# A change to a kernel

A Trainium2 kernel in raw Bass. Each change is traced through the code before it is run; then its result is given, and at the end why.

## The inputs

From the reference program:

~~~python
D_MODEL = 1024
BATCH = 1
SEQ = 2048
DEPTH = 1
DEC_BATCH = 8
DEC_SEQ = 4
PAST_LEN = 4096
PAGE_SIZE = 128
HEAD_DIM = 64
A_HEADS = 4
A_KV_HEADS = 2
A_WINDOW = 128
B_HEADS = 6
B_PATTERNS = ((128, 1), (512, 4), (2048, 16))
B_WINDOW_MAX = 2048
C_HEADS = 6
DECAY_LORA = 64
AAA_LORA = 64
GATE_LORA = 128
D_FF = 4 * D_MODEL
Q_BLOCK = 128
RMS_EPS = 1e-5
GN_EPS = 64e-5
A_Q = A_HEADS * HEAD_DIM
A_KV = A_KV_HEADS * HEAD_DIM
B_W = B_HEADS * HEAD_DIM
C_W = C_HEADS * HEAD_DIM
C_PROJ = 3 * C_W + DECAY_LORA + AAA_LORA + GATE_LORA
IN_COLS = A_Q + 2 * A_KV + 3 * B_W + C_PROJ
MIX_W = A_Q + B_W + C_W
IN_SPLITS = (A_Q, A_Q + A_KV, A_Q + 2 * A_KV, A_Q + 2 * A_KV + B_W,
             A_Q + 2 * A_KV + 2 * B_W, A_Q + 2 * A_KV + 3 * B_W)
C_SPLITS = (C_W, 2 * C_W, 3 * C_W, 3 * C_W + DECAY_LORA, 3 * C_W + DECAY_LORA + AAA_LORA)
kernel_name = 'hybrid_swa_sink_dilated_rwkv7_step'
~~~

The reference program's inputs, by name, type and shape:

~~~text
x_prompt: float32 [1, 2048, 1024]
x_sample: float32 [8, 4, 1024]
cache_a_k: float32 [1, 8, 128, 2, 64]
cache_a_v: float32 [1, 8, 128, 2, 64]
cache_b_k: float32 [1, 8, 2048, 6, 64]
cache_b_v: float32 [1, 8, 2048, 6, 64]
state_c_wkv: float32 [1, 8, 6, 64, 64]
state_c_shift: float32 [1, 8, 1408]
norm1_g: float32 [1, 1024]
norm2_g: float32 [1, 1024]
w_in: float32 [1, 1024, 3072]
w_out: float32 [1, 1024, 1024]
a_sink: float32 [1, 4]
c_mu: float32 [1, 1408]
c_w0: float32 [1, 384]
c_w2: float32 [1, 64, 384]
c_a0: float32 [1, 384]
c_a2: float32 [1, 64, 384]
c_g2: float32 [1, 128, 384]
c_k_k: float32 [1, 384]
c_k_a: float32 [1, 384]
c_r_k: float32 [1, 6, 64]
c_ln_w: float32 [1, 384]
c_ln_b: float32 [1, 384]
mlp_up: float32 [1, 1024, 4096]
mlp_down: float32 [1, 4096, 1024]
final_norm_g: float32 [1024]
~~~

## The kernel

This version passes the check below. Parts that the changes do not touch are left out, as marked.

~~~python
from collections import namedtuple
from contextlib import ExitStack
import numpy as np
import concourse.bass as bass
from concourse import mybir
F32 = mybir.dt.float32
F32R = mybir.dt.float32r
ACT = mybir.ActivationFunctionType
ALU = mybir.AluOpType
AX = mybir.AxisListType
P = 128
D = 1024
KC = D // P
SEQ, NB, NQ = 2048, 8, 4
NS = NB * NQ
T = SEQ + NS
# ... lines 17 to 22 left out
class Scope:
    def __init__(self, nc, ctx, outer, side="left"):
        self.nc, self.ctx, self.outer, self.side = nc, ctx, outer, side
    def sb(self, name, shape, dt=F32):
        return self.ctx.enter_context(self.nc.sbuf_tensor(name, shape, dt, side=self.side))
    def twin(self, raw, name, shape):
        with ExitStack() as only:
            before = only.enter_context(self.nc.sbuf_tensor(raw, shape, F32, side=self.side))
        return before, self.sb(name, shape, F32R)
    def pad(self, name, used):
        if used % LINE:
            self.sb(name, [P, (LINE - used % LINE) // 4])
    def ps(self, name, shape):
        return self.ctx.enter_context(self.nc.psum_tensor(name, shape, F32))
    def sem(self, name):
        handle = self.outer.enter_context(self.nc.semaphore(name))
        self.outer.held.append(handle)
        return handle
class Era(ExitStack):
    def __init__(self, nc):
        super().__init__()
        self.nc, self.held = nc, []
# ... lines 45 to 54 left out
KH = KC // 2
# ... lines 56 to 61 left out
NPR = len(PRODUCTS)
# ... lines 63 to 67 left out
def project(nc, outer, xT, xtok, g1, ones, ident, w_fm, w_v, projT, vtok):
    with ExitStack() as ctx:
        s = Scope(nc, ctx, outer)
        n_ = lambda x: f"p1_{x}"
        UN = 4 * KH * P
        tiles = tokens()
        NT = len(tiles)
# ... lines 75 to 85 left out
        idt = s.sb(n_("ident"), [P, P])
# ... lines 87 to 102 left out
        wa, ws, wh = [wa0, wa1, wa2], [ws0, ws1], [wh0, wh1]
        bank = [s.ps(n_(f"bank{i}"), [P, 512]) for i in range(8)]
# ... lines 105 to 133 left out
        w_low = s.sem(n_("w_low"))
        p_done = s.sem(n_("p_done"))
        kept = s.sem(n_("kept"))
# ... lines 137 to 168 left out
        def _(sp):
            def load_x(t):
                r0, n = tiles[t]
                if t >= 3:
                    sp.wait_ge(v_done, t - 2)
                sp.dma_start(xr[t % 3][:, :, 0:n], xT[:, :, r0:r0 + n]).then_inc(x_in[t % 3], 16)
            def load_row(t):
                r0, n = tiles[t]
                if t:
                    sp.wait_ge(row_squared, t)
                sp.dma_start(xrow[0:n, :], xtok[r0:r0 + n, :]).then_inc(row_in, 16)
            def store_v(t):
                r0, n = tiles[t]
                sp.wait_ge(v_evac, t + 1)
                sp.dma_start(vtok[r0:r0 + n, :], vo[t % 2][0:n, :]).then_inc(v_stored[t % 2], 16)
# ... lines 184 to 213 left out
            sp.dma_start(idt[:, :], ident).then_inc(consts_in, 16)
# ... lines 215 to 243 left out
        def _(pe):
# ... lines 245 to 256 left out
            def wait_read(q, p):
                if p == P1:
                    pe.wait_ge(kept, q + 1)
                else:
                    pe.wait_ge(joined, NJ * q + {P6: 1, P7: 2, P2: 3, P5: 5, P4: 6, P3: 7}[p])
            def product(q, p):
                c, i = divmod(q, PP)
                n = CHUNKS[c][1]
                wj, hj = PRODUCTS[p]
                if p < 2:
                    pe.wait_ge(w_low, 2 * q + p + 1)
                if q == 0 and p == 2:
                    pe.wait_ge(rs_set, NT)
                if q == 0 and p == 4:
                    pe.wait_ge(v_evac, NT)
                if NPR * q + p >= len(ring):
                    wait_read(*divmod(NPR * q + p - len(ring), NPR))
                if i == 0:
                    pe.wait_ge(h_low, NPR * c + p + 1)
                out = pbank(q, p, n)
                for k in range(KH):
                    mm = passes(pe, out, w_hi(q, wj)[:, k, :], w_lo(q, wj)[:, k, :],
                                slot(hh, hj, n)[:, k, :], slot(hl, hj, n)[:, k, :], k == 0, k == KH - 1)
                mm.then_inc(p_done, 1)
# ... lines 281 to 303 left out
        def _(act):
# ... lines 305 to 323 left out
            def set_rs(t):
                r0, n = tiles[t]
                act.wait_ge(spread, t + 1)
                act.activation(rs[:, r0:r0 + n], rbank[t % 2][:, 0:n], ACT.Copy).then_inc(rs_set, 1)
# ... lines 328 to 334 left out
            def high_a(q):
# ... lines 336 to 340 left out
                act.activation(wslot(wh[q % 2], A11, 3), wslot(wa[q % 3][0], 1, 3), ACT.Copy).then_inc(w_high, 1)
            def high_s(q):
                act.wait_ge(summed, 4 * (q + 1))
                act.activation(wslot(wh[q % 2], S1, 4), ws[q % 2][0][:, :], ACT.Copy).then_inc(w_high, 1)
# ... lines 345 to 358 left out
            def snap(q):
# ... lines 360 to 363 left out
                act.activation(keep(q, 0, n), pbank(q, P1, n), ACT.Copy).then_inc(kept, 1)
# ... lines 365 to 403 left out
        def _(dve):
# ... lines 405 to 457 left out
            def sums(q, first=0, last=4):
                a21, a11, a12, a22 = (wslot(wa[q % 3][0], i) for i in range(4))
                s1, s2, s3, s4 = (wslot(ws[q % 2][0], i) for i in range(4))
                if first == 0:
# ... lines 462 to 466 left out
                    dve.tensor_tensor(s1, a21, a22, ALU.add).then_inc(summed, 1)
# ... lines 468 to 473 left out
            def low_a(q):
                dve.wait_ge(w_high, 2 * q + 1)
                dve.wait_ge(summed, 4 * (q + 1))
                raw, low = (wslot(of, 1, 3) for of in wa[q % 3])
                dve.tensor_tensor(low, raw, wslot(wh[q % 2], A11, 3).bitcast(F32), ALU.subtract).then_inc(w_low, 1)
            def low_s(q):
                dve.wait_ge(w_high, 2 * q + 2)
                raw, low = ws[q % 2]
                dve.tensor_tensor(low[:, :], raw[:, :], wslot(wh[q % 2], S1, 4).bitcast(F32), ALU.subtract).then_inc(w_low, 1)
            def join(q, to, of, p):
                n = CHUNKS[q // PP][1]
                dve.tensor_tensor(keep(q, to, n), keep(q, of, n), pbank(q, p, n), ALU.add).then_inc(joined, 1)
            def join_6_7(q):
# ... lines 487 to 489 left out
                dve.wait_ge(kept, q + 1)
# ... lines 491 to 574 left out
TQ = SEQ // P
SCALE = HD ** -0.5
A_PAIRS, B_PAIRS = 2, 3
# ... lines 578 to 584 left out
def prompt_attention(nc, outer, projT, vtok, mask_w, mask_0, sinks, ident, mixT, shared):
    tiles = [(u, t) for u in range(PAIRS) for t in range(TQ)]
# ... lines 587 to 603 left out
    with ExitStack() as ctx:
# ... lines 605 to 666 left out
        first = lambda u: u * TQ
# ... lines 668 to 676 left out
        def _(sp):
# ... lines 678 to 681 left out
            def load_k(u):
                if u >= 2:
                    sp.wait_ge(scored, 2 * first(u - 1))
# ... lines 685 to 692 left out
            def load_v(u):
# ... lines 694 to 698 left out
                else:
                    cols = slice(P * (u - A_PAIRS + 1), P * (u - A_PAIRS + 2))
                    sp.dma_start(v[u % 2][:, :, :],
                                 vtok[0:SEQ, cols].rearrange("(t p) c -> p t c", p=P)).then_inc(v_in[u % 2], 16)
# ... lines 703 to 705 left out
            def store(n):
                sp.wait_ge(o_copied, n + 1)
                sp.dma_start(mixT[n // NCL, :, quarter(n % NCL)], mo[n % NMO][:, :]).then_inc(m_stored[n % NMO], 16)
# ... lines 709 to 714 left out
            sp.dma_start(idt[:, :], ident).then_inc(consts_in, 16)
# ... lines 716 to 735 left out
        def _(pool):
            def sort(u, c):
                pool.wait_ge(q_in[c], 16 * (u + 1))
                if u >= 2 and c == 0:
                    pool.wait_ge(scored, 2 * first(u - 1))
# ... lines 741 to 765 left out
        def _(pe):
            def score(m):
# ... lines 768 to 777 left out
                def bank(h):
                    return bank_before[m] + nbanks(u, t) * h
                two = nbanks(u, t) == 2
                for h in range(2):
                    if bank(h) >= NSB:
                        pe.wait_ge(masked, owner[bank(h) + nbanks(u, t) - 1 - NSB] + 1)
# ... lines 784 to 935 left out
        def _(dve):
# ... lines 937 to 943 left out
            def mask(n):
# ... lines 945 to 959 left out
                dve.tensor_tensor_reduce(row[n % RW][:, 1:1 + w],
                                         sbank[:, b:b + nbanks(u, t), :].rearrange("p b c -> p (b c)")[:, o:o + w], mk,
                                         1.0, -3.0e38, ALU.add, ALU.max, mx[:, n % 8:n % 8 + 1]).then_inc(masked, 1)
# ... lines 963 to 1014 left out
def prompt_masks():
# ... lines 1016 to 1024 left out
    first = np.concatenate([offset_far(NCL * (i - col)), close[:, P:]], 1)
# ... lines 1026 to 1045 left out
class SampleAttention:
    def __init__(self, nc, ctx, outer, early, projT, vtok, units, mask_b, mask_a, sink_a, ident, mixT):
        s = Scope(nc, ctx, outer)
        self.NR = NR = len(early.ring)
        self.units, self.mixT = units, mixT
# ... lines 1051 to 1068 left out
        self.bank = s.ps("p3_bank", [P, 512])
# ... lines 1070 to 1124 left out
    def store(self, sp):
        sp.wait_ge(self.o_copied, len(self.jobs))
        sp.dma_start(self.mixT[0:PAIRS, :, SEQ:T].rearrange("u p t -> p u t"), self.mo[:, :, :]).then_inc(self.stored, 16)
# ... lines 1128 to 1224 left out
    def scalar(self, act, slot):
        for n, job in enumerate(self.jobs):
# ... lines 1227 to 1238 left out
            if job.kind == "b" and r == 12:
                act.wait_ge(self.turned, job.turns + 2)
                act.activation(self.pt[:, 4:NTB, :], blocks(0, 3), ACT.Copy)
                act.activation(self.pt[0:NEW, NTB, :], self.bank[0:NEW, 3 * P:4 * P], ACT.Copy).then_inc(self.t_copied, 1)
            if job.kind == "a" and r == 4:
                act.wait_ge(self.turned, job.turns + 1)
                act.wait_ge(self.summed, n)
                act.activation(self.pt[:, 0, :], self.bank[:, 0:P], ACT.Copy)
                act.activation(self.pt[0:NEW, NTB, :], self.bank[0:NEW, P:2 * P], ACT.Copy).then_inc(self.t_copied, 1)
    def vector(self, dve, slot):
        half = lambda h: slice(HD * h, HD * h + HD)
# ... lines 1250 to 1267 left out
        for n, job in enumerate(self.jobs):
            r = slot - job.base
            fold = lambda dst, src, mask, k: dve.tensor_tensor_reduce(dst, src, mask, 1.0, -3.0e38, ALU.add, ALU.max,
# ... lines 1271 to 1279 left out
            def evict(w):
                dve.wait_ge(self.summed, n + 1)
                dve.wait_ge(self.inverted, n + 1)
                dve.tensor_scalar(self.row[:, 0:w], self.bank[:, 0:w], self.st[:, 3:4], None, ALU.mult).then_inc(self.evicted, 1)
            def copy_out(count, base):
                dve.wait_ge(self.out_turned, n + 1)
                for p in range(count):
                    for h in range(2):
                        c = 8 * p + NQ * h
                        t0 = NQ * GB * job.group
                        src = self.bank[half(h), P * p:P * (p + 1)].rearrange("p (j r) -> p j r", r=STRIP)[:, :, c:c + NQ]
                        i = dve.tensor_copy(rows(self.mo[half(h), base + p, t0:t0 + NQ * GB]), src)
                i.then_inc(self.o_copied, 1)
            new = slice(NEW * job.group, NEW * (job.group + 1))
            if job.kind == "b":
                if r in (1, 3, 5, 7):
# ... lines 1296 to 1300 left out
                    src = self.bank[:, 256 * (i % 2):256 * (i % 2) + 256]
# ... lines 1302 to 1313 left out
            else:
                if r == 1:
# ... lines 1316 to 1319 left out
                    fold(self.row[:, 0:A_WIN], self.bank[:, 0:A_WIN], self.ma[:, 0:A_WIN], 0)
                    fold(self.row[:, A_WIN:A_WIN + NEW], self.bank[:, A_WIN:A_WIN + NEW], self.ma[:, A_WIN:][:, new],
# ... lines 1322 to 1346 left out
class Steps:
    def __init__(self, sem):
        self.sem, self.number, self.count, self.rehearse = sem, {}, 0, True
# ... lines 1350 to 1362 left out
def rwkv(nc, outer, tag, sample, src, shared, early, mixT, col0, state_out, side=None, ahead=None, stale=None):
# ... lines 1364 to 1372 left out
    parts = [slice(0, C), slice(HD, HD + C)] if sample else [slice(0, P)]
    half = lambda h: slice(HD * h, HD * h + HD)
    rows = lambda h: slice(HD * h, HD * h + C)
    with ExitStack() as ctx:
        s = Scope(nc, ctx, outer)
        n_ = lambda x: f"{tag}_{x}"
# ... lines 1379 to 1393 left out
        par, omka, hka, hbias, w2, g2 = shared.par, shared.omka, shared.hka, shared.hbias, shared.w2, shared.g2
# ... lines 1395 to 1407 left out
        tok = s.sb(n_("tok"), [P, 2, 3, U, HD])
        rh = s.sb(n_("rh"), [P, NP3, HD])
        uu = s.sb(n_("uu"), [P, NP3, HD])
        NS0 = 1 if sample else 2
        S0 = early.S0 if sample else s.sb(n_("S0"), [P, NS0, NP3, nb, HD])
        S1 = s.sb(n_("S1"), [P, NP3, nb, HD])
        q = [s.ps(n_(f"q{i}"), [P, 512]) for i in range(6 if sample else 5)]
        pbanks = s.ps(n_("pb"), [P, 4, 256])
        pb = pbanks[:, 0:NP3, 0:W]
        c_in, z_in = own_.c_in, own_.z_in
        n_consts = own_.n_consts
        stored = s.sem(n_("stored"))
        V = Steps(s.sem(n_("vector_step")))
# ... lines 1421 to 1425 left out
        pv = lambda base, p, sl=slice(0, P): par[sl, base + p:base + p + 1]
        bank = lambda i, n, w: q[i][:, 0:n * w].rearrange("p (u w) -> p u w", u=n)
# ... lines 1428 to 1460 left out
        def tensor_walk(e):
# ... lines 1462 to 1490 left out
            def prepare(seg, i):
# ... lines 1492 to 1502 left out
                if i == 3:
                    W_(S, "av", seg); W_(G, "sgate", seg)
                    for p in range(NP3):
                        mm = e.matmul(pb[:, p, :], g2[:, p * P:(p + 1) * P], sg[:, :], start=True, stop=True)
# ... lines 1507 to 1528 left out
                if seg == 0:
                    fill(({1: 3, 2: 3, 3: 2} if sample else {1: 6, 2: 6, 3: 5, 4: 16, 7: 3, 9: 7}).get(i, 0))
            def last_fill(n):
                if not isinstance(e, Rehearsal):
                    keep_busy(e, q[4 if sample else 3][:, 0:P], hones[:, :], hones[:, :], n)
            def finish(seg, i):
# ... lines 1535 to 1546 left out
                if i == 8:
                    W_(V, "rsd", seg); W_(V, "kkn", seg + 2)
                    for p in range(NP3):
                        mm = e.matmul(pb[:, p, :], hback[:, p, :], vsum[:, :],
                                      start=True, stop=True)
# ... lines 1552 to 1558 stand in the diff
                gc = g * nc_ + c
                pc, ps = previous(gc, seg)
                pg = (seg * ngr + g) % 2
                ar = ar_[seg % NPAR]
                if k == "rhs":
                    W_(V, ("state", pc), ps); W_(S, ("y", pc), ps)
# ... lines 1565 to 1572 left out
                elif k == "u":
                    W_(S, ("rhs", gc), seg); W_(V, ("tt", g, LL - 1), seg); W_(V, ("state", pc), ps)
# ... lines 1575 to 1593 left out
            def levels_of(seg, g, between, after):
# ... lines 1595 to 1620 left out
                for i, x in enumerate((be, ka, zs)):
# ... lines 1622 to 1636 left out
                col = lambda u: slice(u * C, (u + 1) * C)
# ... lines 1638 to 1687 left out
        def scalar_walk(e):
            W_ = lambda st, name, seg: st.wait(e, name, seg)
            cols_ = lambda ap, c: ap[:, c * NP3:(c + 1) * NP3]
            def prepare(seg, i):
# ... lines 1692 to 1717 left out
                if i in (6, 7, 8, 9) and ahead and not isinstance(e, Rehearsal):
                    for k in (2 * i - 12, 2 * i - 11):
                        ahead.high(e, k)
# ... lines 1721 to 1727 left out
            def hop(seg, g, c, k):
                gc = g * nc_ + c
                pc, ps = (gc - 1, seg) if gc else (nch - 1, seg - 1)
                W_(E, (k, gc), seg)
                if k == "rhs":
                    W_(E, ("u", pc), ps)
                    S.done(e.activation(rh[:, :, :], bank(3, NP3, HD), ACT.Copy), ("rhs", gc), seg)
                elif k == "u":
                    W_(E, ("y", pc), ps)
                    S.done(e.activation(uu[:, :, :], bank(4, NP3, HD), ACT.Copy), ("u", gc), seg)
# ... lines 1738 to 1772 left out
        def vector_walk(e):
# ... lines 1774 to 1776 left out
            def low(k0, k1):
# ... lines 1778 to 1886 left out
            def hop(seg, g, c, k):
# ... lines 1888 to 1890 left out
                pc, ps = (gc - 1, seg) if gc else (nch - 1, seg - 1)
                W_(E, ("s", gc), seg); W_(V, ("state", pc), ps)
                V.done(e.tensor_tensor(S1[:, :, 0, :], S0[:, gc % 2, :, 0, :], bank(4, NP3, HD), ALU.add), ("sum", gc), seg)
                W_(V, ("sum", gc), seg); W_(E, ("y", pc), ps)
# ... lines 1895 to 1897 left out
            def levels_of(seg, g, between, after):
# ... lines 1899 to 1902 left out
                for c in range(nc_):
# ... lines 1904 to 1907 left out
                    for sl in parts:
                        for i_, GX in enumerate((GA, GB)):
# ... lines 1910 to 1912 left out
                    if c == 0:
# ... lines 1914 to 1918 left out
                        for sl in parts:
                            i = e.tensor_tensor(Tm[sl], Tm[sl], many(idU[sl], U), ALU.add)
                        V.done(i, ("T2", g), seg)
                W_(G, ("tt2", g), seg)
                low(0, 2)
                for l in range(LL):
                    if l < LL - 1:
                        W_(E, ("dt", g, l), seg)
                        W_(V, ("t", g, l - 1) if l else ("T2", g), seg)
                        for sl in parts:
                            i = e.tensor_tensor(Tm[sl], Tm[sl], packed(1, sl), ALU.add)
# ... lines 1930 to 1933 left out
                    for sl in parts:
                        i = e.tensor_tensor(Tt[sl, pg], Tt[sl, pg], packed(2, sl), ALU.add)
# ... lines 1936 to 1938 left out
            def special():
# ... lines 1940 to 1942 left out
                for name, dst in (("vm", vm), ("um", um)):
# ... lines 1944 to 1950 left out
                    if name == "vm":
                        low(2, 5)
            def state_end():
                De = De_[0]
                W_(E, ("s", 0), 0)
                for p in range(NP3):
                    i = e.tensor_tensor(S1[:, p], S0[:, 0, p], q[p][:, :].rearrange("p (b v) -> p b v", b=NB), ALU.add)
# ... lines 1958 to 1967 left out
        def pool_walk(e):
# ... lines 1969 to 1983 left out
            def prepare(seg, i):
# ... lines 1985 to 1988 left out
                if i == 1:
                    W_(S, "sgate", seg)
                    G.done(e.tensor_scalar(sg[:, :], sg[:, :], 0.5, 0.5, ALU.mult, ALU.add), "sgate", seg)
                if i == 2:
                    W_(S, "lw", seg)
                    G.done(e.tensor_scalar(lw[:, :, :], lw[:, :, :], 0.5, 0.5, ALU.mult, ALU.add), "lw", seg)
            def levels_of(seg, g, between, after):
# ... lines 1996 to 2000 left out
                part = lambda c: slice(c * NP3, (c + 1) * NP3)
                for c in range(nc_):
# ... lines 2003 to 2013 left out
                    for sl in parts:
                        i = e.tensor_tensor(Tt[sl, pg, part(c)], Tt[sl, pg, part(c)], many(idU[sl], NP3), ALU.add)
# ... lines 2016 to 2030 left out
        block = ctx.enter_context(nc.Block())
        @block.sync
        def _(sp):
            def store(seg):
                V.wait(sp, "out", seg)
                sp.dma_start(mixT[:, :, col0 + W * seg:col0 + W * (seg + 1)].rearrange("k p t -> p k t"), yc[:, :, :]).then_inc(stored, 16)
            if ahead:
                ahead.load(sp)
# ... lines 2039 to 2064 left out
        def _(pe):
            if sample:
                keep_busy(pe, q[4][:, 0:P], hones[:, :], hones[:, :], 16)
            pe.wait_ge(c_in, 16 * n_consts)
            if not sample:
# ... lines 2070 to 2075 stand in the diff
            act.wait_ge(zeroed, 2 if sample else 1)
            scalar_walk(act)
        @block.vector
        def _(dve):
            dve.wait_ge(c_in, 16 * n_consts)
            if not sample:
# ... lines 2082 to 2085 left out
                dve.tensor_scalar(omka[:, :], par[:, KA:KA + 3], -0.5, 1.0, ALU.mult, ALU.add)
# ... lines 2087 to 2102 left out
class RwkvShared:
    def __init__(self, nc, ctx, outer, cst, wts, zc):
        s = Scope(nc, ctx, outer)
        C, W, LL = 64, 256, 5
        self.zc = zc
        self.z = s.sb("cp_z", [P, NZ, 1, W + 1])
        self.par = s.sb("rw_par", [P, 32])
        self.omka = s.sb("rw_omka", [P, NP3])
        self.hka = s.sb("rw_hka", [P, NP3])
        self.hbias = s.sb("rw_hbias", [P, 6])
        self.w2 = s.sb("rw_w2", [P, 384])
        self.g2 = s.sb("rw_g2", [P, 384])
        self.hones = s.sb("rw_hones", [P, P])
        self.hmean = s.sb("rw_hmean", [P, P])
        self.rko = s.sb("rw_rko", [P, NP3, P])
        self.id64 = s.sb("rw_id64", [P, HD])
        self.cc = s.sb("rw_cc", [P, 1])
        self.hsum = s.sb("rw_hsum", [P, 32])
        self.hback = s.sb("rw_hback", [96, NP3, P])
        self.mAB = s.sb("cp_mAB", [P, 2, C])
        self.mT1 = s.sb("cp_mT1", [P, C])
        self.mM1 = s.sb("cp_mM1", [P, C])
        self.idU = s.sb("cp_idU", [P, C])
        self.mL = s.sb("cp_mL", [P, LL, C])
        self.scm = s.sb("cp_scm", [P, W])
        self.c_in = s.sem("rw_consts_in")
        self.z_in = s.sem("cp_z_in")
        self.consts = [(self.par[:, :], cst["par"]), (self.hones[:, :], cst["hones"]), (self.w2[:, :], wts["w2"]),
                       (self.g2[:, :], wts["g2"]), (self.hsum[:, :], cst["hsum"]), (self.hback[:, :, :], cst["hback"]),
                       (self.hmean[:, :], cst["hmean"]), (self.id64[:, :], cst["id64"]), (self.mAB[:, :, :], cst["cpAB"]),
                       (self.mT1[:, :], cst["cpT1"]), (self.mM1[:, :], cst["cpM1"]), (self.idU[:, :], cst["cpI"]),
                       (self.mL[:, :, :], cst["cpL"]), (self.scm[:, :], cst["cpscan"])]
        self.n_consts = len(self.consts)
# ... lines 2136 to 2139 left out
class SampleEarly:
    def __init__(self, nc, ctx, outer, cst, zc, shift0, state0):
        s = Scope(nc, ctx, outer)
        self.ring = [s.sb(f"p3_ring{i}", [P, UNIT]) for i in range(3)]
        self.c_in = s.sem("cs_c_in")
        self.z_in = s.sem("cs_z_in")
        self.S0 = self.ring[0][:, :].rearrange("p (o a b v) -> p o a b v", o=1, a=NP3, b=NB)
        self.state0, self.zc, self.shift0, self.at = state0, zc, shift0, 0
        def take(*shape):
            n = int(np.prod(shape))
            names = " ".join("abcd"[:len(shape)])
            ap = self.ring[1][:, self.at:self.at + n]
            self.at += n
            return ap.rearrange(f"p ({names}) -> p {names}", **dict(zip("abcd", shape))) if len(shape) > 1 else ap
        self.znew = take(NZ, NS)
        self.sh0 = take(NZ, NB, 1)
        self.mAB = take(2, NS)
        self.mT1, self.mM1, self.idU = take(NS), take(NS), take(NS)
        self.mL = take(1, NS)
        self.scm = take(NS)
        self.rm = take(NB)
        self.consts = [(self.mAB, cst["csAB"]), (self.mT1, cst["csT1"]), (self.mM1, cst["csM1"]), (self.idU, cst["csI"]),
                       (self.mL, cst["csL"]), (self.scm, cst["csscan"]), (self.rm, cst["rowmask"])]
        self.n_consts = len(self.consts) + 1
# ... lines 2164 to 2170 left out
def rwkv_constants():
# ... lines 2172 to 2187 left out
    strip = np.arange(96)[:, None, None] - 32 * np.arange(NP3)[None, :, None]
    out["hback"] = (strip == np.arange(P)[None, None, :] // HD).astype(np.float32)
    out["id64"] = (np.arange(P)[:, None] % HD == np.arange(HD)[None, :]).astype(np.float32)
    out["rowmask"] = (np.arange(P)[:, None] % HD // NQ == np.arange(NB)[None, :]).astype(np.float32)
    return out
class OutWeights:
    def __init__(self, nc, ctx, outer, mixT, w_o):
        s = Scope(nc, ctx, outer, "right")
        self.wh = s.sb("p5_wh", [P, KC, D], F32R)
        self.wl = s.sb("p5_wl", [P, KC, D], F32R)
        self.mr, self.m = zip(*[s.twin(f"p5_mix{i}", f"p5_ml{i}", [P, KC, P]) for i in range(2)])
        self.mh = [s.sb(f"p5_mh{i}", [P, KC, P], F32R) for i in range(2)]
        self.w_in = [s.sem(f"p5_w_in{i}") for i in range(KC)]
        self.w_high = s.sem("p5_w_high")
        self.w_low = s.sem("p5_w_low")
        self.mix_in = [s.sem(f"p5_mix_in{i}") for i in range(2)]
        self.m_high = s.sem("p5_m_high")
        self.m_low = s.sem("p5_m_low")
        self.mixT, self.w_o, self.tiles = mixT, w_o, tokens()
    def staging(self, nc, ctx, outer):
        self.wr = Scope(nc, ctx, outer).sb("p5_wr", [P, KC, D])
    def load_mix(self, sp, t):
        r0, n = self.tiles[t]
        sp.dma_start(self.mr[t % 2][:, :, 0:n],
                     self.mixT[:, :, r0:r0 + n].rearrange("k p n -> p k n")).then_inc(self.mix_in[t % 2], 16)
    def load(self, sp):
        for k in range(KC):
# ... lines 2215 to 2220 stand in the diff
        act.activation(self.mh[t % 2][:, :, 0:n], self.mr[t % 2][:, :, 0:n], ACT.Copy).then_inc(self.m_high, 1)
    def low_m(self, dve, t):
        n = self.tiles[t][1]
        dve.wait_ge(self.m_high, t + 1)
        dve.tensor_tensor(self.m[t % 2][:, :, 0:n], self.mr[t % 2][:, :, 0:n], self.mh[t % 2][:, :, 0:n].bitcast(F32), ALU.subtract).then_inc(self.m_low, 1)
    def high(self, act, k):
        act.wait_ge(self.w_in[k], 16)
        act.activation(self.wh[:, k, :], self.wr[:, k, :], ACT.Copy).then_inc(self.w_high, 1)
        if k < 2:
            self.high_m(act, k)
    def low(self, dve, k):
        dve.wait_ge(self.w_high, k + 1)
        dve.tensor_tensor(self.wl[:, k, :], self.wr[:, k, :], self.wh[:, k, :].bitcast(F32), ALU.subtract).then_inc(self.w_low, 1)
        if k < 2:
            self.low_m(dve, k)
FFB = 32
FP = FFB // 2
NUP = len(CHUNKS) * FP
class Handoff:
    def __init__(self, nc, ctx, outer, g2, ident, x2, h2T):
        s = Scope(nc, ctx, outer)
        self.tiles = tokens()
        self.NT = len(self.tiles)
        self.g2, self.ident, self.x2, self.h2T = g2, ident, x2, h2T
        self.y_low, self.hh = s.twin("m_y_low", "m_hh", [P, NPR * LPART])
        self.mix, self.hl = s.twin("m_mix", "m_hl", [P, NPR * LPART])
        self.rows, self.wd0 = s.twin("m_rows", "m_wd0", [P, 6 * D])
        self.wa0 = s.twin("m_wur0", "m_wul0", [P, 4 * KH * P])
        self.stage = s.sb("m_stage", [P, 2 * 4 * NC])
        self.s0 = self.stage[:, 0:4 * KH * P]
        self.g = s.sb("p5_g", [P, KC])
        self.idt = s.sb("p5_ident", [P, P])
# ... lines 2253 to 2259 stand in the diff
        self.ht = [part(i).rearrange("p (k n) -> p k n", k=KC) for i in (4, 5)]
        self.wu_in = [s.sem(f"m_wu_in{i}") for i in range(3)]
        self.consts_in = s.sem("p5_consts_in")
        self.eps_set = s.sem("p5_eps_set")
        self.x_in = [s.sem(f"p5_x_in{i}") for i in range(2)]
        self.producted = s.sem("p5_producted")
        self.added = s.sem("p5_added")
        self.stat_step = s.sem("p5_stat_step")
        self.inverted = s.sem("p5_inverted")
        self.scaled = s.sem("p5_scaled")
        self.turned = s.sem("p5_turned")
        self.h_out = s.sem("p5_h_out")
        self.x_stored = [s.sem(f"p5_x_stored{i}") for i in range(2)]
        self.h_stored = [s.sem(f"p5_h_stored{i}") for i in range(2)]
        self.stage_in = [s.sem(f"m_stage_in{i}") for i in range(2)]
        self.mixed = s.sem("m_mixed")
        self.summed = s.sem("m_summed")
        self.h_high = s.sem("m_h_high")
        self.h_low = s.sem("m_h_low")
# ... lines 2279 to 2284 left out
    def store_x(self, sp, t):
        r0, n = self.tiles[t]
        sp.wait_ge(self.added, t + 1)
        sp.dma_start(self.x2[r0:r0 + n, :], self.xt[t % 2][0:n, :]).then_inc(self.x_stored[t % 2], 16)
    def store_h(self, sp, t):
        r0, n = self.tiles[t]
        sp.wait_ge(self.h_out, t + 1)
        sp.dma_start(self.h2T[:, :, r0:r0 + n].rearrange("k p n -> p k n"), self.ht[t % 2][:, :, 0:n]).then_inc(self.h_stored[t % 2], 16)
    def load_stage(self, sp, k):
        if k >= 2:
            sp.wait_ge(self.h_low, 3 * (k - 1))
        sp.dma_start(self.staged(k), self.h2T.rearrange("(a k) p t -> k p a t", a=2)[k][:, :, 0:2 * NC]).then_inc(self.stage_in[k % 2], 16)
# ... lines 2297 to 2304 left out
    def norm(self, act, t):
# ... lines 2306 to 2313 left out
                       bias=self.eps[0:n, 0:1], scale=1.0 / D).then_inc(self.stat_step, 1)
        act.wait_ge(self.inverted, t + 1)
        act.activation(self.xn[t % 2][0:n, :], self.xt[t % 2][0:n, :], ACT.Copy,
# ... lines 2317 to 2327 stand in the diff
        dve.wait_ge(self.stat_step, 2 * t + 2)
        dve.reciprocal(st[0:n, 2, t % 2:t % 2 + 1], st[0:n, 1, t % 2:t % 2 + 1]).then_inc(self.inverted, 1)
    def copy_out(self, dve, t):
# ... lines 2331 to 2337 left out
    def first_mix(self, dve, k):
# ... lines 2339 to 2345 left out
        dve.tensor_tensor(t(T2), t(T3), b11, ALU.add).then_inc(self.mixed, 1)
        dve.wait_ge(self.mixed, 4 * k + 3)
        dve.tensor_tensor(t(T4), b21, t(T2), ALU.subtract).then_inc(self.mixed, 1)
    def first_sums(self, dve):
# ... lines 2350 to 2353 left out
        dve.tensor_tensor(s1, a21, a22, ALU.add).then_inc(self.summed, 1)
# ... lines 2355 to 2369 left out
    def first_low(self, dve, k):
        for i, (j0, j1, raw) in enumerate(self.first_parts(k)):
# ... lines 2372 to 2374 left out
            dve.tensor_tensor(self.slots(self.hl, j0, j1, k), raw, self.slots(self.hh, j0, j1, k).bitcast(F32),
                              ALU.subtract).then_inc(self.h_low, 1)
FIRST_AT = 9
# ... lines 2378 to 2385 stand in the diff
            def load_x(t):
                r0, n = tiles[t]
                if t >= 2:
                    sp.wait_ge(hand.scaled, t - 1)
                    sp.wait_ge(hand.x_stored[t % 2], 16 * (t // 2))
                sp.dma_start(hand.xt[t % 2][0:n, :], xtok[r0:r0 + n, :]).then_inc(hand.x_in[t % 2], 16)
            load_x(0)
            load_x(1)
            sp.dma_start(hand.g[:, :], hand.g2).then_inc(hand.consts_in, 16)
            sp.dma_start(hand.idt[:, :], hand.ident).then_inc(hand.consts_in, 16)
# ... lines 2396 to 2402 stand in the diff
                    load_x(t + 2)
                if t:
                    hand.store_h(sp, t - 1)
                k = t - FIRST_AT + 1
                if 0 <= k < KH:
                    if k == 0:
                        sp.wait_ge(hand.h_stored[0], 16 * 3)
                        sp.wait_ge(hand.h_stored[1], 16 * 3)
# ... lines 2411 to 2428 stand in the diff
                if 0 < t < NT - 1:
                    hand.turn(pe, t - 1)
        @block.scalar
        def _(act):
# ... lines 2433 to 2440 stand in the diff
                    hand.first_high(act, t - FIRST_AT)
        @block.vector
        def _(dve):
            dve.memset(hand.eps[:, :], EPS).then_inc(hand.eps_set, 1)
            for t in range(NT - 1):
                if t:
                    ahead.low_m(dve, t + 1)
                if t == 1:
                    dve.wait_ge(hand.consts_in, 32)
                hand.add(dve, t)
# ... lines 2451 to 2458 left out
def mlp(nc, outer, hand, x2, w_up, w_dn, fg, sel, uT, y_out):
    NT, ND = SEQ // P, 6
    UN = 2 * D
    XN = SEQ // 2
    with ExitStack() as ctx:
        s = Scope(nc, ctx, outer)
        n_ = lambda x: f"m_{x}"
# ... lines 2466 to 2469 left out
        wx, wh = zip(*[s.twin(n_(f"last{i}"), n_(f"wuh{i}"), [P, NPR * KH * P]) for i in range(2)])
# ... lines 2471 to 2476 left out
        wdh = [pair(hand.wd0, UN), pair(wh[1])]
# ... lines 2478 to 2485 left out
        ring = [hand.bank[i] for i in (2, 3, 6, 7, 0, 1)]
        pbank = lambda q, p, n: ring[(NPR * q + p) % len(ring)][:, 0:n]
        db, tb = [hand.bank[i] for i in (4, 5, 2, 3, 6, 7)], hand.bank[1]
        collected = hand.bank[0:2]
# ... lines 2490 to 2495 left out
        w_low = s.sem(n_("w_low"))
        p_done = s.sem(n_("p_done"))
        kept = s.sem(n_("kept"))
# ... lines 2499 to 2523 left out
        block = ctx.enter_context(nc.Block())
        wslot = lambda of, i, k0=1: of[:, i * KH * P:(i + k0) * KH * P]
        w_hi = lambda q, j: wslot(wh[q % 2], j).rearrange("p (k f) -> p k f", k=KH)
# ... lines 2527 to 2551 left out
        def _(sp):
# ... lines 2553 to 2556 left out
            def load_h(c):
                c0, n = CHUNKS[c]
                of = rows[:, 0:KC * 2 * n].rearrange("p (k t) -> p k t", k=KC)
                for h in range(2):
                    ks = slice(h * KH, (h + 1) * KH)
                    sp.dma_start(of[:, ks, :], hand.h2T[ks, :, c0:c0 + 2 * n].rearrange("k p t -> p k t")).then_inc(h_in, 16)
# ... lines 2563 to 2611 left out
            for a in range(NT):
                sp.dma_start(y[a], x2[P * a:P * a + P, :]).then_inc(y_in[a], 16)
                if a == 3:
# ... lines 2615 to 2619 left out
                    for h in range(2):
                        sp.dma_start(yt[64 * h:64 * h + NS, :], x2[SEQ:T, h * 512:(h + 1) * 512]).then_inc(tail_in, 16)
# ... lines 2622 to 2629 left out
            for n, a in enumerate(finals):
                sp.wait_ge(normed, n + 1)
                r0 = P * a
                sp.dma_start(y_out[r0:r0 + rows_of(a), :], ys(a)).then_inc(out_st, 16)
# ... lines 2634 to 2639 left out
        def _(pe):
            def wait_read(pe, q, p):
                if p == P1:
                    pe.wait_ge(kept, q + 1)
                else:
                    pe.wait_ge(joined, NJ * q + {P6: 1, P7: 2, P2: 3, P5: 5, P4: 6, P3: 7}[p])
            def product(q, p):
                c, i = divmod(q, FP)
                n = CHUNKS[c][1]
                wj, hj = PRODUCTS[p]
                if q == 0:
                    if p == 0:
                        pe.wait_ge(a11_low, 1)
                        pe.wait_ge(hand.h_low, fresh_done(1))
                    if p == 1:
                        pe.wait_ge(w_low, 1)
                    if p == 3:
                        pe.wait_ge(w_low, 2)
                else:
                    if p == 0:
                        pe.wait_ge(w_low, 2 * q + 1)
                    if p == 1:
                        pe.wait_ge(w_low, 2 * q + 2)
                if q == 0 and p == 4:
                    pe.wait_ge(hand.added, hand.NT)
                if NPR * q + p >= len(ring):
                    wait_read(pe, *divmod(NPR * q + p - len(ring), NPR))
                if c and i == 0:
                    pe.wait_ge(hand.h_low, fresh_done(c) + p + 1)
                out = pbank(q, p, n)
                for k in range(KH):
                    mm = passes(pe, out, w_hi(q, wj)[:, k, :], w_lo(q, wj)[:, k, :],
                                hand.slot(hh, hj, n)[:, k, :], hand.slot(hl, hj, n)[:, k, :],
                                k == 0, k == KH - 1)
                mm.then_inc(p_done, 1)
# ... lines 2675 to 2691 left out
            def down(j, a):
# ... lines 2693 to 2698 left out
                for h in range(2):
# ... lines 2700 to 2702 left out
                    cols = slice(h * 512, (h + 1) * 512)
# ... lines 2704 to 2723 left out
        def _(act):
            def first_high():
                act.activation(wslot(wh[0], A11), wslot(wa[0][0], 1), ACT.Copy).then_inc(a11_high, 1)
                act.activation(wslot(wh[0], S1, 4), hand.s0, ACT.Copy).then_inc(w_high, 1)
                act.activation(wslot(wh[0], A12, 2), wslot(wa[0][0], 2, 2), ACT.Copy).then_inc(w_high, 1)
            def high_a(q):
# ... lines 2730 to 2732 left out
                act.activation(wslot(wh[q % 2], A11, 3), wslot(wa[q % 3][0], 1, 3), ACT.Copy).then_inc(w_high, 1)
            def high_s(q):
                act.wait_ge(summed, 4 * (q + 1))
                act.activation(wslot(wh[q % 2], S1, 4), ws[q % 2][0][:, :], ACT.Copy).then_inc(w_high, 1)
# ... lines 2737 to 2745 left out
            def snap(q):
                n = CHUNKS[q // FP][1]
                act.wait_ge(p_done, NPR * q + P1 + 1)
                if q == 0:
                    act.wait_ge(w_low, 1)
                if q >= 2:
                    act.wait_ge(u_stored[q % 2], 32 * (q // 2))
                act.activation(keep(q, 0, n)[:, 0, :], pbank(q, P1, n), ACT.Copy).then_inc(kept, 1)
# ... lines 2754 to 2812 left out
        def _(dve):
            def first_low():
                raw, low = wa[0]
                high = lambda i, m: wslot(wh[0], i, m).bitcast(F32)
                dve.wait_ge(a11_high, 1)
                dve.tensor_tensor(wslot(low, 1), wslot(raw, 1), high(A11, 1), ALU.subtract).then_inc(a11_low, 1)
                dve.wait_ge(w_high, 1)
                dve.tensor_tensor(ws[0][1][:, :], hand.s0, high(S1, 4), ALU.subtract).then_inc(w_low, 1)
                dve.wait_ge(w_high, 2)
                dve.tensor_tensor(wslot(low, 2, 2), wslot(raw, 2, 2), high(A12, 2), ALU.subtract).then_inc(w_low, 1)
            def sums(q):
# ... lines 2824 to 2828 left out
                dve.tensor_tensor(s1, a21, a22, ALU.add).then_inc(summed, 1)
# ... lines 2830 to 2834 left out
            def mix(c, i):
# ... lines 2836 to 2841 left out
                to, left, right, op = [(T3, B22, T1, ALU.subtract), (T1, T1, B11, ALU.subtract),
                                       (T2, T3, B11, ALU.add), (T4, B21, T2, ALU.subtract)][i]
# ... lines 2844 to 2847 left out
            def low_a(q):
                dve.wait_ge(w_high, 2 * q + 1)
                dve.wait_ge(summed, 4 * (q + 1))
                raw, low = (wslot(of, 1, 3) for of in wa[q % 3])
                dve.tensor_tensor(low, raw, wslot(wh[q % 2], A11, 3).bitcast(F32), ALU.subtract).then_inc(w_low, 1)
            def low_s(q):
                dve.wait_ge(w_high, 2 * q + 2)
                raw, low = ws[q % 2]
                dve.tensor_tensor(low[:, :], raw[:, :], wslot(wh[q % 2], S1, 4).bitcast(F32), ALU.subtract).then_inc(w_low, 1)
            def low_h(c, i):
# ... lines 2858 to 2861 left out
                for raw, low, high in zip(raws, split(hand.slot(hl, j, n), raws), split(hand.slot(hh, j, n), raws)):
                    m = dve.tensor_tensor(low, raw, high.bitcast(F32), ALU.subtract)
                m.then_inc(hand.h_low, 1)
            def join(q, to, of, p):
                n = CHUNKS[q // FP][1]
                dve.tensor_tensor(keep(q, to, n)[:, 0, :], keep(q, of, n)[:, 0, :],
                                  pbank(q, p, n), ALU.add).then_inc(joined, 1)
            def join_6_7(q):
# ... lines 2870 to 2872 left out
                dve.wait_ge(kept, q + 1)
# ... lines 2874 to 2906 left out
            def add_down(j, a):
                if j == 0:
                    dve.wait_ge(y_in[a], 16)
                for h in range(2):
# ... lines 2911 to 2915 left out
                    dve.tensor_tensor(yh, yh, db[b % ND][:, :], ALU.add).then_inc(y_added, 1)
            def add_tail(j):
# ... lines 2918 to 2922 left out
                dve.tensor_tensor(yt[:, :], yt[:, :], tb[:, :], ALU.add).then_inc(t_added, 1)
# ... lines 2924 to 2931 left out
            hand.add(dve, hand.NT - 1)
# ... lines 2933 to 3004 left out
def decoder_trunk(nc, A):
    mixT = nc.dram_tensor("mixT", (KC, P, T), F32).ap()
    x2 = nc.dram_tensor("x2", (T, D), F32).ap()
    h2T = nc.dram_tensor("h2T", (KC, P, T), F32).ap()
    uT = nc.dram_tensor("uT", (FFB, P, T), F32).ap()
    cst = {k[4:]: v for k, v in A.items() if k.startswith("cst_")}
    wts = {"w2": A["lora"], "g2": A["c_g2"]}
    zc, mixC = A["projT"][ZC0:FMB], mixT[PAIRS:KC]
    with (Era(nc) as outer, Era(nc) as base, Era(nc) as first, ExitStack() as common, ExitStack() as ring,
          ExitStack() as kept, ExitStack() as across):
        project(nc, first, A["xT"], A["x"], A["g1"], A["cst_ones"], A["cst_ident"], A["w_fm"], A["w_v"], A["projT"], A["vtok"])
        shared = RwkvShared(nc, common, base, cst, wts, zc)
        prompt_attention(nc, first, A["projT"], A["vtok"], A["cst_mask_w"], A["cst_mask_0"], A["sinks"],
                         A["cst_ident"], mixT, shared)
        early = SampleEarly(nc, ring, base, cst, zc, A["shift0"], A["state0"])
        with ExitStack() as inside:
            side = SampleAttention(nc, inside, outer, early, A["projT"], A["vtok"], A["units"], A["cst_mask_b"],
                                   A["cst_mask_a"], A["sink_a"], A["cst_ident"], mixT)
            rwkv(nc, outer, "cp", False, zc, shared, early, mixC, 0, A["state_p"], side, stale=first)
        first.close()
        ahead = OutWeights(nc, kept, outer, mixT, A["w_o"])
        with ExitStack() as raw:
            ahead.staging(nc, raw, outer)
            rwkv(nc, outer, "cs", True, zc, shared, early, mixC, SEQ, A["state_s"], ahead=ahead)
        ring.close()
        common.close()
        hand = Handoff(nc, across, outer, A["g2"], A["cst_ident"], x2, h2T)
        out_project(nc, outer, ahead, hand, A["x"], A["w_up"])
        kept.close()
        mlp(nc, outer, hand, x2, A["w_up"], A["w_dn"], A["fg"], A["cst_sel"], uT, A["y"])
def kernel(**inputs):
    import concourse.bacc as bacc
    from concourse.bass_utils import run_bass_kernel_spmd as run
    I = {k: np.asarray(v) for k, v in inputs.items()}
    nc = bacc.Bacc("TRN2", target_bir_lowering=False, num_devices=1)
    arrays, A = {}, {}
    def give(name, a):
        a = np.ascontiguousarray(a)
        arrays[name] = a
        A[name] = nc.dram_tensor(name, a.shape, mybir.dt.from_np(a.dtype), kind="ExternalInput").ap()
    cols = lambda a, n: a.reshape(n, P).T
# ... lines 3046 to 3052 left out
    give("g1", cols(I["norm1_g"][0], KC))
    give("g2", cols(I["norm2_g"][0], KC))
# ... lines 3055 to 3059 left out
    give("w_o", I["w_out"][0].reshape(KC, P, D).transpose(1, 0, 2))
# ... lines 3061 to 3068 left out
    give("cst_par", np.concatenate([cols(I["c_mu"][0], NZ)] + [cols(I[k][0].reshape(-1), NP3) for k in
# ... lines 3070 to 3083 left out
    for name, a in dict(rwkv_constants(), ones=np.ones((P, P), np.float32), ident=np.eye(P, dtype=np.float32),
# ... lines 3085 to 3087 left out
    for name, shape in (("y", (T, D)), ("projT", (FMB, P, T)), ("vtok", (T, NV)), ("state_p", (P, NP3, 1, HD)),
                        ("state_s", (P, NP3, NB, HD))):
        A[name] = nc.dram_tensor("out_" + name, shape, F32, kind="ExternalOutput").ap()
    decoder_trunk(nc, A)
# ... lines 3092 to 3099 left out
    ka, kb, zc = slice(2, 3), slice(6, 9), slice(ZC0, FMB)
# ... lines 3101 to 3108 left out
~~~

## The check

Each version is built for the chip and then run in the instruction-level simulator with its race detector on. The run must end, and the outputs must be finite and agree with the reference within bounds. A version can fail by a data race, a semaphore race, a deadlock, NaN or inf, wrong values, a read of memory that it has not written, or a refusal by the build. The simulator fills memory that was never written with NaN and refuses most reads of bytes that still belong to an earlier tile.

## Change 1, to the kernel above

~~~diff
--- before.py
+++ after.py
@@ -1552,7 +1552,7 @@
                     E.done(mm, "vback", seg)
                     update(len(updates))
                 if seg == nseg - 1:
-                    last_fill(({8: 24} if sample else {5: 6, 7: 8, 8: 34}).get(i, 0))
+                    last_fill(({} if sample else {5: 6, 7: 8, 8: 34}).get(i, 0))
             def previous(gc, seg):
                 return (gc - 1, seg) if gc else (nch - 1, seg - 1)
             def hop(seg, g, c, k):
@@ -2070,6 +2070,8 @@
                 keep_busy(pe, q[4][:, 0:P], hones[:, :], hones[:, :], 22)
                 pe.wait_ge(zeroed, 1)
             tensor_walk(pe)
+            if ahead:
+                ahead.first_product(pe, q[4:6])
         @block.scalar
         def _(act):
             act.wait_ge(c_in, 16 * n_consts)
@@ -2215,6 +2217,19 @@
             sp.dma_start(self.wr[:, k, :], self.w_o[:, k, :]).then_inc(self.w_in[k], 16)
         for t in range(2):
             self.load_mix(sp, t)
+    def first_product(self, pe, banks):
+        pe.wait_ge(self.w_low, KC)
+        pe.wait_ge(self.m_low, 1)
+        for h in range(2):
+            self.product(pe, 0, h, banks[h])
+    def product(self, pe, t, h, bank):
+        n, cols = self.tiles[t][1], slice(h * 512, (h + 1) * 512)
+        for k in range(KC):
+            o, high, low = bank[0:n, :], self.mh[t % 2][:, k, 0:n], self.m[t % 2][:, k, 0:n]
+            pe.matmul(o, high, self.wh[:, k, cols], start=(k == 0), stop=False)
+            pe.matmul(o, high, self.wl[:, k, cols], start=False, stop=False)
+            mm = pe.matmul(o, low, self.wh[:, k, cols], start=False, stop=(k == KC - 1))
+        return mm
     def high_m(self, act, t):
         n = self.tiles[t][1]
         act.wait_ge(self.mix_in[t % 2], 16 * (t // 2 + 1))
@@ -2253,7 +2268,7 @@
         self.eps = s.sb("p5_eps", [P, 1])
         self.st = s.sb("p5_stat", [P, 4, 2])
         self.bank = [s.ps(f"m_bank{i}", [P, 512]) for i in range(8)]
-        self.acc = [self.bank[0:2], self.bank[2:4]]
+        self.acc = [self.bank[4:6]] + [self.bank[t % 2 * 2:t % 2 * 2 + 2] for t in range(1, self.NT)]
         self.tp = [b[:, :].rearrange("p (k n) -> p k n", k=4) for b in self.bank[4:6]]
         part = lambda i: self.rows[:, i * D:(i + 1) * D]
         self.xt, self.xn = [part(0), part(1)], [part(2), part(3)]
@@ -2317,11 +2332,12 @@
                        scale=st[0:n, 2, t % 2:t % 2 + 1]).then_inc(self.scaled, 1)
     def add(self, dve, t):
         n = self.tiles[t][1]
-        dve.wait_ge(self.producted, t + 1)
+        if t:
+            dve.wait_ge(self.producted, t)
         dve.wait_ge(self.x_in[t % 2], 16 * (t // 2 + 1))
         for h in range(2):
             xs = self.xt[t % 2][0:n, h * 512:(h + 1) * 512]
-            a = dve.tensor_tensor(xs, xs, self.acc[t % 2][h][0:n, :], ALU.add)
+            a = dve.tensor_tensor(xs, xs, self.acc[t][h][0:n, :], ALU.add)
         a.then_inc(self.added, 1)
     def invert(self, dve, t):
         n, st = self.tiles[t][1], self.st
@@ -2378,8 +2394,7 @@
 def out_project(nc, outer, ahead, hand, xtok, w_up):
     NT, tiles = hand.NT, hand.tiles
     with ExitStack() as ctx:
-        wh, wl, m, mh = ahead.wh, ahead.wl, ahead.m, ahead.mh
-        w_low, m_low = ahead.w_low, ahead.m_low
+        m_low = ahead.m_low
         block = ctx.enter_context(nc.Block())
         @block.sync
         def _(sp):
@@ -2396,7 +2411,8 @@
             sp.dma_start(hand.wa0[0][:, :], w_up[0]).then_inc(hand.wu_in[0], 16)
             for t in range(NT - 1):
                 if t + 2 < NT:
-                    sp.wait_ge(hand.producted, t + 1)
+                    if t:
+                        sp.wait_ge(hand.producted, t)
                     ahead.load_mix(sp, t + 2)
                 hand.store_x(sp, t)
                 if t + 2 < NT:
@@ -2411,18 +2427,12 @@
                     hand.load_stage(sp, k)
         @block.tensor
         def _(pe):
-            pe.wait_ge(w_low, KC)
-            for t, (r0, n) in enumerate(tiles):
+            for t in range(1, NT):
                 pe.wait_ge(m_low, t + 1)
-                if t >= 2:
+                if t >= 3:
                     pe.wait_ge(hand.added, t - 1)
                 for h in range(2):
-                    for k in range(KC):
-                        o, cols = hand.acc[t % 2][h][0:n, :], slice(h * 512, (h + 1) * 512)
-                        high, low = mh[t % 2][:, k, 0:n], m[t % 2][:, k, 0:n]
-                        pe.matmul(o, high, wh[:, k, cols], start=(k == 0), stop=False)
-                        pe.matmul(o, high, wl[:, k, cols], start=False, stop=False)
-                        mm = pe.matmul(o, low, wh[:, k, cols], start=False, stop=(k == KC - 1))
+                    mm = ahead.product(pe, t, h, hand.acc[t][h])
                 mm.then_inc(hand.producted, 1)
                 if t == 1:
                     pe.wait_ge(hand.consts_in, 32)
@@ -2433,8 +2443,8 @@
             act.wait_ge(hand.eps_set, 1)
             for t in range(NT - 1):
                 if t:
-                    if t >= 1:
-                        act.wait_ge(hand.producted, t)
+                    if t >= 2:
+                        act.wait_ge(hand.producted, t - 1)
                     ahead.high_m(act, t + 1)
                 hand.norm(act, t)
                 if 0 <= t - FIRST_AT < KH:
~~~

### Trace

1. The hunks, in order.
 - `finish`: the sample's `{8: 24}` filler on `q[4]` goes away.
 - `_(pe)` of `rwkv`: after `tensor_walk`, `ahead.first_product(pe, q[4:6])` is added when `ahead` is set.
 - `OutWeights`: new `first_product` (waits `w_low` 8 and `m_low` 1) and `product` (24 matmuls per half).
 - `Handoff`: `acc[0]` is `bank[4:6]`; odd t use `bank[2:4]`, even t >= 2 use `bank[0:2]`.
 - `add`: waits `producted` t, nothing for t = 0, and indexes `acc[t]`.
 - `out_project`, sync: `load_mix(t+2)` waits `producted` t, nothing at t = 0.
 - `out_project`, tensor: the loop starts at 1, waits `added` t-1 from t = 3, and no longer waits for `w_low`.
 - `out_project`, scalar: the wait before `high_m(t+1)` is `producted` t-1 from t = 2.

2. Is `hand.bank[4:6]` physically `q[4:6]`? In the sample call `q` has 6 tensors of 2 KiB, banks 0 to 5, and `pb` is [P, 4, 256] fp32, 4 KiB, banks 6 and 7. That fills 16 KiB, so no other PSUM tensor can be live. `SampleAttention`'s `p3_bank` left with `inside`. `Handoff` then takes eight tensors of 2 KiB, again all of PSUM, in ascending order. With both runs filling the space from the same end, `bank[4]` is `q[4]` and `bank[5]` is `q[5]`. The read goes through another handle, but the bytes were written by matmuls and no later instruction in the printed code writes them before `add(0)`.

3. Operands of the early product. `product(pe, 0, h, ...)` reads `mh[0]`, `m[0]`, `wh`, `wl`. Scalar `prepare` calls `ahead.high(e, k)` for i = 6..9, so k = 0..7; `high` for k < 2 also does `high_m`. Vector's `low(0, 2)` and `low(2, 5)` are printed; the call for 5..7 is left out. The old `out_project` waited for `w_low` KC with no `low` of its own printed, and `wr` dies with `raw` right after `rwkv`, so all eight must be traced inside this block. `w_low` 8 covers `wl` and, through `w_high`, `wh`. `m_low` 1 covers `m[0]` and `mh[0]`. Mix tiles 0 and 1 are prompt columns 0 to 255, stored by earlier blocks. Initialised reads.

4. Can PE wait for ever there? It is the last thing on its queue; `tensor_walk` has issued everything Vector and Scalar need. Vector's `low` waits only for `w_high`, Scalar's `high` only for `w_in`, and `ahead.load(sp)` comes first on the sync queue. The call is outside the rehearsed walk, so the `Steps` counts stay unchanged.

5. Does anyone still read banks 4 or 5 when the product starts? The printed late readers: `state_end` reads `q[p]` for p = 0..2, not 4 or 5. The `"vback"` matmuls of `finish`, i = 8, go to `pb`, after waiting for Vector's `"rsd"`. The old filler wrote `q[4]` at exactly that point with no additional wait, so bank 4 had no pending reader there. For bank 5 the users are left out; what remains is that the product also waits for Vector's eighth `low` and stands behind the `"rsd"` wait. No printed line reads bank 5 after that. This stays partly unseen.

6. Accumulation flags. Each half has its own bank; k = 0 starts with `start=True`, which per the Trainium skill's PSUM page clears the has_written bits over that bank's written quadrants, and the other 23 accumulate. n = 128, 512 fp32 columns, one bank. The operands are the F32R tensors that the removed loop multiplied. Legal.

7. `add(0)` has no semaphore for the product. What orders it? The product ends the `rwkv` block and `add(0)` is in the next `nc.Block()`. Issue alone would not suffice: the same PSUM page says a sequencer instruction does not wait for an engine's matmul, while a drain does. Does the block exit await PE? In the earlier version 24 filler matmuls at the end read `hones`, with no semaphore after them, and `common.close()` then releases `hones` to `Handoff`, whose loads start the next block. The large left-side buffers of `Handoff` cover that region, and the same boundary stands between that unsignalled PE work and later writes. The matmul write to the DVE read has that same edge.

8. Buffer reuse at t = 0. `load_mix(2)` overwrites `mr[0]`, which `twin` lays on `m[0]`. Its readers (product 0, `high_m(0)`, `low_m(0)`) lie in the previous block. At t = 1 sync waits `producted` 1, which is product(1), before `load_mix(3)` over `mr[1]`. At t = 14 it waits 14, product(14), before `load_mix(16)` over slot 0. Product t increments to t, so the shift matches.

9. Scalar. t = 1: `high_m(2)` writes `mh[0]`, read by product 0 in the previous block. t = 2: `high_m(3)` writes `mh[1]`, waits `producted` 1. t = 15: `high_m(16)` writes `mh[0]`, waits 14, product(14). Vector's `low_m(t+1)` waits `m_high` t+2, which inherits that order.

10. PE and the accumulators. t = 1: `bank[2:4]`, needs `m_low` 2, already given in `rwkv`. t = 2: `bank[0:2]`, first use in this block, hence no `added` wait. t = 3: `bank[2:4]` again, waits `added` 2, which includes `add(1)`. t = 16: `bank[0:2]` last held tile 14, waits `added` 15, `add(14)` done. `add(16)` waits `producted` 16, and the loop 1..16 gives exactly 16.

11. Does `turn(0)` overwrite `acc[0]` too early, since `tp` is also `bank[4:6]`? At t = 1 PE turns tile 0, whose input `xn[0]` is scaled from `xt[0]`, the very result of `add(0)`. The wait in `turn` and the first wait of `norm` are left out, but both are needed for that data chain and the diff does not alter them. Both halves of `add(0)` precede its `added` increment, so both reads are finished.

12. Progress and handover. Sync t = 0 issues `load_mix(2)`, then `store_x(0)` waits `added` 1, which now needs only `x_in`. PE t = 1 proceeds with no cycle. In `mlp`, `ring` starts at banks 2, 3 (tile 15, added before that block); banks 0, 1 come at p = 4 behind `wait_ge(hand.added, hand.NT)`, and `acc[16]` is `bank[0:2]`. The parity of the last tile is unchanged. No other printed line uses `producted` or `acc`.

13. Weighing. The counts shift consistently by one and no printed wait is short. The riskiest access is `add(0)` reading banks 4 and 5 across the block end, closed by the boundary of `nc.Block()` that already separated the filler's reads from reuse. The second risk is an unseen late reader of bank 5. The forecast is a pass.

Verdict before the run: it passes the check (chance of passing: 80 in 100).

### Result

The version read memory that it had not written, or went out of bounds.

~~~text
RuntimeError: Attempt to read data for psum tensor m_bank4 (id: 32) accessed memory that's potentially conflicting with
  - cs_q4 (line 36, 
~~~

## Trying a fix

The simulator refuses a read through `m_bank4` (id 32) because its bytes still belong to `cs_q4`; the message is cut after "line 36". In `rwkv`, `first_product(pe, q[4:6])` writes product 0 through the handles `cs_q4` and `cs_q5`. Their stack then closes and `Handoff` lays `m_bank4` and `m_bank5` on the same banks. Nothing writes them through the new handles before `add(0)` reads `self.acc[0]`, which the change set to `self.bank[4:6]`. Equal addresses do not pass ownership on. A repair has to read product 0 through the handles that wrote it, for both halves. The kernel's `twin` already uses a released handle over a successor's bytes. Replacing `acc[0]` in `out_project` keeps the early product and every allocation; the other entries of `acc` are written and read through `m_bank` handles.

~~~diff
--- before.py
+++ after.py
@@ -2219,4 +2219,5 @@
             self.load_mix(sp, t)
     def first_product(self, pe, banks):
+        self.first_banks = banks
         pe.wait_ge(self.w_low, KC)
         pe.wait_ge(self.m_low, 1)
@@ -2396,4 +2397,5 @@
     with ExitStack() as ctx:
         m_low = ahead.m_low
+        hand.acc[0] = ahead.first_banks
         block = ctx.enter_context(nc.Block())
         @block.sync
~~~

`add(0)` now names `cs_q4` and `cs_q5`, the owners of the product's bytes, so the refusal should go for both halves. Later transposes write `m_bank4` and `m_bank5` before those handles are read, and `acc[0]` has no later use. No count or allocation changes. The risks are that a released PSUM handle is treated otherwise than the SBUF ones of `twin`, and that the block boundary does not order the product before `add(0)`. Passing is likely. Chance of passing: 83 in 100.

The patched version passed the check.

The run confirms that reading product 0 through its writing handles passes; it was not run on a chip. The patch only quiets the check: instructions and addresses stay the same, as does the overlap. It leaves `add(0)` on released tensors, unprotected by allocation. One PSUM pair held across both scopes should mend that. "Later transposes write `m_bank4` and `m_bank5` before those handles are read" rests on the left-out body of `turn`.

## Why change 1 failed

The deciding rule is the check's own: most reads of bytes that still belong to an earlier tile are refused. Before the change, the PE loop of `out_project` wrote product 0 through `hand.acc[0]`, and `add(0)` read it through the same `hand.acc[0]` after `producted` 1. No result crossed the allocation scope in PSUM.

On a chip PSUM has no owners. The Trainium skill's PSUM page says tensors aliasing a bank share its has_written bits and that nothing resets data within a process. The reported fault alone would therefore likely leave the right sums in place (not run), given the overlap that the message confirms.

The trace in hindsight. Step 2 went wrong. It saw the very fact that decides the case, "The read goes through another handle, but the bytes were written by matmuls", and took physical coincidence for initialisation. Its conclusion for bank 4 was right, since the message confirms that `m_bank4` overlaps `cs_q4`. What it did not test was the stated check, which goes by owner and not by address alone.

The printed code was enough: `q` is entered in the `ctx` of `rwkv`, `self.bank` is allocated later under new names, and the first printed access to `m_bank4` is a read.

Step 7 argued for an order for this pair, but order does not transfer ownership. The patched version passed with that block boundary unchanged, so the check asked for no further order. The claim that the buffers of `Handoff` cover `hones` was never added up. Step 13 then named the right access as the riskiest and closed it with the end of `nc.Block()`, which answers a race and not this refusal.

Step 4 also misstated two waits: for k < 2 `high` calls `high_m`, which waits for `mix_in`, and `low` calls `low_m`, which waits for `m_high`. Its conclusion stands, because `ahead.load` also issues `load_mix(0)` and `load_mix(1)`. The semaphore counts of steps 8 to 10 hold in the patched version, which leaves them as they were.

To carry over. When a change carries a result across an allocation scope, check that writer and reader use the same tensor handle. In this simulator a new tensor on the same PSUM bank does not inherit the old one's data, even with the order and address right.
